# A change to a kernel

A Trainium2 kernel in Tile. Each change is traced through the code before it is run; then its result is given, and at the end why.

## The reference

~~~python
import jax, jax.numpy as jnp
from jax import lax
import numpy as np
D_MODEL = 1024
BATCH = 1
SEQ = 1024
DEPTH = 1
CONV_CH = D_MODEL
CONV_WIDTH = 31
N_HEADS = 16
HEAD_DIM = 64
ATTN_DIM = N_HEADS * HEAD_DIM
DILATION_GROUPS = ((128, 1), (512, 4), (2048, 16))
ATTN_BLOCK = 128
D_FF = 2816
FFN_CONV_WIDTH = 3
EPS = 1e-6
SPLITS = (2 * CONV_CH, 2 * CONV_CH + ATTN_DIM, 2 * CONV_CH + 2 * ATTN_DIM, 2 * CONV_CH + 3 * ATTN_DIM)
IN_COLS = 2 * CONV_CH + 3 * ATTN_DIM + 2 * D_MODEL
kernel_name = "hybrid_conformer_conv_dilated_attn_block"
def rms_norm(x, g):
    xf = x.astype(jnp.float32)
    xf = xf * lax.rsqrt(jnp.mean(xf * xf, axis=-1, keepdims=True) + EPS)
    return (xf * g.astype(jnp.float32)).astype(x.dtype)
def causal_depthwise_conv(u, w, b):
    width, ch = w.shape
    out = lax.conv_general_dilated(
        u, w[:, None, :].astype(u.dtype), window_strides=(1,), padding=[(width - 1, 0)],
        dimension_numbers=('NWC', 'WIO', 'NWC'), feature_group_count=ch)
    return out + b.astype(u.dtype)
def alibi_slopes(n_heads):
    return 2.0 ** (-8.0 * jnp.arange(1, n_heads + 1, dtype=jnp.float32) / n_heads)
def dilated_window_attention(q, k, v, slopes, window, dilation):
    B, S, H, Dh = q.shape
    n_back = window // dilation
    L = S // dilation
    nb = -(-L // ATTN_BLOCK)
    Lp = nb * ATTN_BLOCK
    def to_sub(t):
        t = t.reshape(B, L, dilation, H, Dh).transpose(0, 2, 1, 3, 4).reshape(B * dilation, L, H, Dh)
        t = jnp.pad(t, ((0, 0), (0, Lp - L), (0, 0), (0, 0)))
        return t.reshape(B * dilation, nb, ATTN_BLOCK, H, Dh)
    def with_prev(t):
        prev = jnp.pad(t, ((0, 0), (1, 0), (0, 0), (0, 0), (0, 0)))[:, :-1]
        return jnp.concatenate([prev, t], axis=2)
    qb = to_sub(q)
    kc = with_prev(to_sub(k))
    vc = with_prev(to_sub(v))
    scores = jnp.einsum('nbqhd,nbkhd->nbhqk', qb, kc)
    steps = (jnp.arange(ATTN_BLOCK)[:, None] + ATTN_BLOCK) - jnp.arange(2 * ATTN_BLOCK)[None, :]
    valid = (steps >= 0) & (steps <= n_back)
    first_block = (jnp.arange(nb) == 0)[:, None, None]
    prev_cols = (jnp.arange(2 * ATTN_BLOCK) < ATTN_BLOCK)[None, None, :]
    valid = valid[None] & ~(first_block & prev_cols)
    dist = (steps * dilation).astype(jnp.float32)
    scores = scores - slopes[:, None, None] * dist
    scores = jnp.where(valid[None, :, None], scores, -jnp.inf)
    m = jnp.max(scores, axis=-1, keepdims=True)
    p = jnp.exp(scores - m)
    den = jnp.sum(p, axis=-1)
    o = jnp.einsum('nbhqk,nbkhd->nbqhd', p, vc) / jnp.swapaxes(den, 2, 3)[..., None]
    lse = jnp.swapaxes(m[..., 0] + jnp.log(den), 2, 3)
    def from_sub(t):
        rest = t.shape[3:]
        t = t.reshape(B, dilation, Lp, *rest)[:, :, :L]
        return jnp.swapaxes(t, 1, 2).reshape(B, S, *rest)
    return from_sub(o), from_sub(lse)
def setup_inputs(seed: int = 0) -> dict:
    key = jax.random.key(seed)
    ks = jax.random.split(key, 18)
    f32 = jnp.float32
    def nrm(k, shape, scale):
        return jax.random.normal(k, shape, f32) * scale
    return {
        'x': nrm(ks[0], (BATCH, SEQ, D_MODEL), 1.0),
        'norm1_g': 1.0 + nrm(ks[1], (DEPTH, D_MODEL), 0.1),
        'w_in': nrm(ks[2], (DEPTH, D_MODEL, IN_COLS), D_MODEL ** -0.5),
        'gate_b': nrm(ks[3], (DEPTH, 2 * D_MODEL), 0.02),
        'conv_w': nrm(ks[4], (DEPTH, CONV_WIDTH, CONV_CH), CONV_WIDTH ** -0.5),
        'conv_b': nrm(ks[5], (DEPTH, CONV_CH), 0.02),
        'conv_norm_g': 1.0 + nrm(ks[6], (DEPTH, CONV_CH), 0.1),
        'w_conv_out': nrm(ks[7], (DEPTH, CONV_CH, D_MODEL), CONV_CH ** -0.5),
        'q_norm_g': 1.0 + nrm(ks[8], (DEPTH, HEAD_DIM), 0.1),
        'k_norm_g': 1.0 + nrm(ks[9], (DEPTH, HEAD_DIM), 0.1),
        'w_attn_out': nrm(ks[10], (DEPTH, ATTN_DIM, D_MODEL), ATTN_DIM ** -0.5),
        'w_out': nrm(ks[11], (DEPTH, D_MODEL, D_MODEL), D_MODEL ** -0.5),
        'norm2_g': 1.0 + nrm(ks[12], (DEPTH, D_MODEL), 0.1),
        'w_up': nrm(ks[13], (DEPTH, D_MODEL, 2 * D_FF), D_MODEL ** -0.5),
        'ffn_conv_w': nrm(ks[14], (DEPTH, FFN_CONV_WIDTH, 2 * D_FF), FFN_CONV_WIDTH ** -0.5),
        'ffn_conv_b': nrm(ks[15], (DEPTH, 2 * D_FF), 0.02),
        'w_down': nrm(ks[16], (DEPTH, D_FF, D_MODEL), D_FF ** -0.5),
    }
def reference(x, norm1_g, w_in, gate_b, conv_w, conv_b, conv_norm_g, w_conv_out,
              q_norm_g, k_norm_g, w_attn_out, w_out, norm2_g, w_up, ffn_conv_w,
              ffn_conv_b, w_down):
    B, S, _ = x.shape
    slopes = alibi_slopes(N_HEADS)
    for l in range(DEPTH):
        h = rms_norm(x, norm1_g[l])
        z = h @ w_in[l].astype(h.dtype)
        glu_in, q, k, v, gate_logits = jnp.split(z, SPLITS, axis=-1)
        a_val, a_gate = jnp.split(glu_in, 2, axis=-1)
        a = a_val * jax.nn.sigmoid(a_gate)
        a = causal_depthwise_conv(a, conv_w[l], conv_b[l])
        a = jax.nn.silu(rms_norm(a, conv_norm_g[l]))
        y_a = a @ w_conv_out[l].astype(a.dtype)
        q = rms_norm(q.reshape(B, S, N_HEADS, HEAD_DIM), q_norm_g[l]).astype(jnp.float32) * HEAD_DIM ** -0.5
        k = rms_norm(k.reshape(B, S, N_HEADS, HEAD_DIM), k_norm_g[l]).astype(jnp.float32)
        v = v.reshape(B, S, N_HEADS, HEAD_DIM).astype(jnp.float32)
        outs, lses = [], []
        for window, dilation in DILATION_GROUPS:
            o_g, lse_g = dilated_window_attention(q, k, v, slopes, window, dilation)
            outs.append(o_g)
            lses.append(lse_g)
        mix = jax.nn.softmax(jnp.stack(lses), axis=0)
        o = jnp.einsum('gbsh,gbshd->bshd', mix, jnp.stack(outs))
        o = o.astype(x.dtype).reshape(B, S, ATTN_DIM)
        y_b = o @ w_attn_out[l].astype(o.dtype)
        g = jax.nn.sigmoid(gate_logits + gate_b[l].astype(gate_logits.dtype))
        g_a, g_b = jnp.split(g, 2, axis=-1)
        x = x + (g_a * y_a + g_b * y_b) @ w_out[l].astype(x.dtype)
        h = rms_norm(x, norm2_g[l])
        u = causal_depthwise_conv(h @ w_up[l].astype(h.dtype), ffn_conv_w[l], ffn_conv_b[l])
        u_val, u_gate = jnp.split(u, 2, axis=-1)
        x = x + (jax.nn.silu(u_gate) * u_val) @ w_down[l].astype(x.dtype)
    return x
_drawn_inputs = setup_inputs
def setup_inputs(seed=0):
    import zlib
    import numpy as np
    out = dict(_drawn_inputs(seed))
    spreads = {}
    factors = {'gate_b': 8.0, 'conv_b': 4.126, 'q_norm_g': 4.121, 'k_norm_g': 3.58, 'ffn_conv_b': 4.043}
    for name, (base, spread) in spreads.items():
        noise = np.random.default_rng([zlib.crc32(name.encode()), seed]).standard_normal(out[name].shape)
        drawn = base * np.exp(spread * noise) if base else spread * noise
        out[name] = __import__('jax').numpy.asarray(drawn.astype(out[name].dtype))
    for name, factor in factors.items():
        out[name] = (out[name] * factor).astype(out[name].dtype)
    return out
~~~

## The kernel

This version passes the check below. Parts that the changes do not touch are left out, as marked.

~~~python
import itertools
from collections import deque
from contextlib import ExitStack
import numpy as np
import concourse.bass as bass
import concourse.bacc as bacc
import concourse.tile as tile
from concourse import mybir
from concourse.bass_utils import run_bass_kernel_spmd
from concourse.masks import make_identity
from concourse._compat import with_exitstack
F32 = mybir.dt.float32
F32R = mybir.dt.float32r
AF = mybir.ActivationFunctionType
ALU = mybir.AluOpType
AX = mybir.AxisListType
PSUM = bass.MemoryType.PSUM
DRAM = bass.MemoryType.DRAM
P = 128
D = 1024
T = 1024
KT = D // P
H = 16
DH = 64
DFF = 2816
FT = DFF // P
CW = 31
FW = 3
EPS = 1e-6
LAG = 2
WARM = 7
FRONT = (0, 1, 0, 0, 0, 0, 1, 1)
BEHIND = (0, 1, 0, 2, 2, 0, 1, 1)
BACK = 12
READ = 5
DEEP = 2
NEAR_END = 4
VALUES = 6
COPIES = (-1, 0, 1)
APART = (2, 3, 4, 5, 6)
# ... lines 41 to 47 stand in the diff
C_CB = C_CW + KT * CW
C_CG = C_CB + KT
C_GB = C_CG + KT
C_FW = C_GB + 2 * KT
C_FB = C_FW + 2 * FT * FW
C_QG = C_FB + 2 * FT
C_KG = C_QG + 1
C_N = C_KG + 1
@with_exitstack
def block_kernel(ctx: ExitStack, tc: tile.TileContext, x, xT, x0, g2, pack, mask,
                 w_first, w_ch, w_qkv, w_co, w_ao, w_o, w_up, w_down, out):
    nc = tc.nc
    act, dve, pool, pe, sp = nc.scalar, nc.vector, nc.gpsimd, nc.tensor, nc.sync
    cst = ctx.enter_context(tc.tile_pool(name="cst", bufs=1))
    wp = ctx.enter_context(tc.tile_pool(name="wp", bufs=1))
    psB = ctx.enter_context(tc.tile_pool(name="psB", bufs=4, space=PSUM))
    pairs_cm = tc.tile_pool(name="psA", bufs=2, space=PSUM)
    psA = [pairs_cm.__enter__()]
    dr = ctx.enter_context(tc.tile_pool(name="dr", bufs=1, space=DRAM))
    def big_ps(name):
        return psA[0].tile([P, T], F32, tag="A", name=name)
    def bank_ps(name):
        return psB.tile([P, 512], F32, tag="B", name=name)
    pk = cst.tile([P, C_N], F32, name="pk")
    ident = cst.tile([P, P], F32, name="ident")
    ones = cst.tile([P, P], F32, name="ones")
    mhalf = cst.tile([P, 8], F32, name="mhalf")
    few = cst.tile([P, 8], F32, name="few")
    qkg, warm = few[:, 0:1], few[:, 1:8]
    def split(hi, lo, src):
        act.activation(hi, src, AF.Copy)
        dve.tensor_tensor(out=lo, in0=src, in1=hi.bitcast(F32), op=ALU.subtract)
    def stage(src, name):
        raw = wp.tile([P, 1024], F32, tag="raw", bufs=4, name=f"raw_{name}")
        sp.dma_start(raw.rearrange("p (a b) -> p a b", a=src.shape[1]) if len(src.shape) == 3 else raw, src)
        return raw
    def wsplit(src, name):
        hi = wp.tile([P, 1024], F32R, tag="whi", bufs=4, name=f"hi_{name}")[:, : src.shape[1]]
        lo = wp.tile([P, 1024], F32R, tag="wlo", bufs=4, name=f"lo_{name}")[:, : src.shape[1]]
        split(hi, lo, src)
        return hi, lo
    def wpiece(src, name, raw=None):
        raw = stage(src, name) if raw is None else raw
# ... lines 91 to 107 left out
        for half in range(2):
# ... lines 109 to 111 left out
        half, c0 = tt // 4, (tt % 4) * P
# ... lines 113 to 131 left out
    dq, dk = ([dr.tile([P, 2, 4, T], F32R, name=f"{n}{i}") for i in range(2)] for n in ("dq", "dk"))
    dv = [dr.tile([T, 8, P], F32R, name=f"dv{i}") for i in range(2)]
    db12 = [dr.tile([P, 4, 512], F32R, name=f"db12_{i}") for i in range(2)]
    dgate = [dr.tile([P, T], F32, name=f"dgate{i}") for i in range(16)]
    da = dr.tile([P, KT, T], F32, name="da")
    dya = [dr.tile([P, T], F32, name=f"dya{i}") for i in range(8)]
    do_ = dr.tile([KT, 2, P, T], F32, name="do")
    dff = [dr.tile([P, T], F32, name=f"dff{i}") for i in range(FT)]
# ... lines 140 to 144 left out
    count = [0, 0, 0]
    marks = [0, 0]
    def ask_piece(hi, lo, src):
        pieces.append((hi, lo, src, count[2]))
        count[0] += 1
    half_done, highs = [], []
    def piece_low():
        while half_done:
            hi, lo, src = half_done.pop(0)
            dve.tensor_tensor(out=lo, in0=src, in1=hi.bitcast(F32), op=ALU.subtract)
            count[1] += 1
    def piece_high(age=0):
        if pieces and count[2] - pieces[0][3] >= age:
            hi, lo, src, _ = pieces.popleft()
            highs.append(act.activation(hi, src, AF.Copy))
            half_done.append((hi, lo, src))
# ... lines 161 to 164 left out
    def side_steps(hT, da, firsts, seconds):
# ... lines 166 to 174 left out
        def ask_conv(half, k):
# ... lines 176 to 178 left out
            marks[half] = count[0]
        def gate(c, half):
            def go(w):
# ... lines 182 to 189 left out
                for _ in range(KT - 1):
                    yield next(steps)
                next(steps)
# ... lines 193 to 196 left out
            uses.append((w_ch[16 + c], f"gt{c}", go))
        def conv_out(c, half):
            def go(w):
# ... lines 200 to 203 left out
                for _ in range(KT - 1):
                    yield next(steps)
                next(steps)
# ... lines 207 to 210 left out
            uses.append((w_co[c], f"co{c}", go))
        for half in (1, 0):
            for c in firsts:
                gate(c, half)
        for half in range(2):
# ... lines 216 to 226 left out
        for i, (_, n, go) in enumerate(uses):
            while len(got) < min(len(keys), keys.index(n) + 3):
# ... lines 229 to 232 left out
                got[keys[k]] = w, count[0]
# ... lines 234 to 236 left out
            while count[1] < need:
                one_piece()
            yield from go(w)
    def load_split(dst, src, half, name, ks=range(0, KT, 2)):
# ... lines 241 to 254 left out
    p1_cm = tc.tile_pool(name="ph1", bufs=1)
    p1 = p1_cm.__enter__()
    if True:
        def room(n, a):
            t = pT.tile([P, 2048], F32, tag=f"{n}{a}", name=f"room_{n}{a}")
            return [t[:, 0:1024], t[:, 1024:2048]]
        rooms = [t for n, a in (("t1", 0), ("t1", 1), ("t2", 0), ("t2", 1)) for t in room(n, a)]
        rooms4 = room("t4", 1)
        g1c = p1.tile([P, KT], F32, name="g1c")
        bias2 = p1.tile([P, KT], F32, name="bias2")
        xt_ = [[rooms4[i - 2] if i > 1 and not half else
                p1.tile([P, CW - 1 + T], F32, tag="apad", bufs=9, name=f"xT{half}_{i}") for i in range(4)]
               for half in range(2)]
        xts = [[t[:, 0 if i or half else KT :][:, 0:T].rearrange("p (a b) -> p a b", a=2) for i, t in enumerate(ts)]
# ... lines 269 to 271 left out
        of_piece = lambda ts, k: ts[k // 2][:, k % 2 * 512 : k % 2 * 512 + 512]
        raw0 = [wp.tile([P, 1024], F32, tag="raw", bufs=4, name=f"raw_gv{n}") for n in range(4)]
        def first_weights(k):
            for i, c in enumerate(sides(k)):
                sp.dma_start(of_piece(raw0, k)[:, c],
                             w_first[k].rearrange("p c -> (p c)").rearrange("(i p c) -> i p c", i=len(sides(k)), p=P)[i])
        for k in range(KT):
            if k:
                sp.dma_start(xk(0, k), xT[0, k])
            else:
                sp.dma_start(xt_[0][0][:, 0 : KT + 512], x0)
            first_weights(k)
        xn = [None] * 8
        def natural(tt):
            xn[tt] = rooms[tt - 2] if tt > 1 else p1.tile([P, CW - 1 + T], F32, tag="apad", bufs=9, name=f"xn_{tt}")[:, 0:T]
            return sp.dma_start(xn[tt], x[tt * P : (tt + 1) * P, :])
        for tt in range(4, 8):
            natural(tt)
        for i in range(4):
            sp.dma_start(xts[1][i], xT[1, 2 * i : 2 * i + 2].rearrange("k p t -> p k t"))
        for tt in range(2):
            natural(tt)
        pool.memset(ones, 1.0)
        make_identity(nc, ident)
        pool.memset(mhalf, -0.5)
        pool.tensor_copy(g1c, xt_[0][0][:, 0:KT])
        hT = hb_tiles(hb1, "hT")
        st1 = p1.tile([P, 2, 8], F32, name="st1")
        fr = p1.tile([P, 8], F32R, name="fr")
        ones_r = p1.tile([P, P], F32R, name="ones_r")
        def squares(tt):
            act.activation(xn[tt], xn[tt], AF.Square, accum_out=st1[:, 0, tt : tt + 1])
        def factors(half):
            c = slice(half * 4, half * 4 + 4)
            rstd_of(st1[:, 1, c], st1[:, 0, c], D, st1[:, 0, c])
        def spread(half):
            ps = bank_ps(f"psr_{half}")
            for i, dg in enumerate(dgs[half]):
                pe.matmul(ps, ones_r, dg, start=(i == 0), stop=(i == 1))
            return ps
# ... lines 312 to 318 stand in the diff
                                  in1=f.unsqueeze(2).to_broadcast([P, 4, P]), op=ALU.mult)
            dve.tensor_scalar(fr[:, c], st1[:, 1, c], 1.0, None, op0=ALU.mult)
            diagonal(dgs[half][0], fr[:, c].bitcast(F32))
            dve.tensor_tensor(out=st1[:, 1, c], in0=st1[:, 1, c], in1=fr[:, c].bitcast(F32), op=ALU.subtract)
            diagonal(dgs[half][1], st1[:, 1, c])
        rows = [None, None]
        def high(half, k, scale=None):
            kw = {} if scale is None else {"scale": scale}
            act.activation(hT[0][half][:, k, :], xk(half, k), AF.Copy, **kw)
        def raw_high(k):
            if k:
                high(0, k, g1c[:, k : k + 1])
            else:
                dve.tensor_scalar(hT[0][0][:, 0, :], xk(0, 0), xt_[0][0][:, 0:1], 1.0, op0=ALU.mult, op1=ALU.mult)
        def raw_low(k):
            dve.scalar_tensor_tensor(out=hT[1][0][:, k, :], in0=xk(0, k), scalar=g1c[:, k : k + 1],
                                     in1=hT[0][0][:, k, :].bitcast(F32), op0=ALU.mult, op1=ALU.subtract)
        def normed(half, k):
            dve.scalar_tensor_tensor(out=xk(half, k), in0=xk(half, k), scalar=g1c[:, k : k + 1],
                                     in1=rows[half], op0=ALU.mult, op1=ALU.mult)
        def low(half, k):
            return dve.tensor_tensor(out=hT[1][half][:, k, :], in0=xk(half, k), in1=hT[0][half][:, k, :].bitcast(F32),
                              op=ALU.subtract)
        wfirst = [[wp.tile([P, 1024], F32R, tag=t, bufs=4, name=f"{t}_gv{n}") for n in range(4)] for t in ("whi", "wlo")]
        def first_split(k):
            raw, hi, lo = (of_piece(t, k) for t in (raw0, *wfirst))
            for c in sides(k):
                act.activation(hi[:, c], raw[:, c], AF.Copy)
                dve.tensor_tensor(out=lo[:, c], in0=raw[:, c], in1=hi[:, c].bitcast(F32), op=ALU.subtract)
        glu0 = {}
        def pair(c, half, ks, passes, which):
            o = glu0[c, half][which]
            at = slice((2 * c + which) * P, (2 * c + which + 1) * P)
            for k in ks:
                for wa, ha in passes:
                    pe.matmul(o, of_piece(wfirst[wa], k)[:, at], hT[ha][half][:, k, :],
# ... lines 355 to 362 stand in the diff
            if half == 0:
                padded(c)
            a = apad[c][:, :, 15 + half * 256 : 15 + half * 256 + 256]
            g, v = glu0.pop((c, half))
            sg = rooms[6 + half][:, c * 512 : c * 512 + 512]
            if raw:
                dve.tensor_tensor(out=sg, in0=g, in1=rows[half], op=ALU.mult)
                act.activation(sg, sg, AF.Sigmoid)
                dve.tensor_tensor(out=a, in0=turns(v), in1=turns(rows[half]), op=ALU.mult)
                dve.tensor_tensor(out=a, in0=a, in1=turns(sg), op=ALU.mult)
            else:
                act.activation(sg, g, AF.Sigmoid)
                dve.tensor_tensor(out=a, in0=turns(v), in1=turns(sg), op=ALU.mult)
        def banks(c, half, big):
            if big:
                t = big_ps(f"glu_{c}_{half}")
                glu0[c, half] = t[:, 0:512], t[:, 512:1024]
            else:
                glu0[c, half] = [bank_ps(f"glu{n}_{c}_{half}") for n in "gv"]
        ENG = mybir.EngineType
        HH, HL, LH = ((0, 0),), ((0, 1),), ((1, 0),)
        a, b = range(4), range(4, 8)
        with tc.manual_schedule(engines={ENG.Activation, ENG.DVE, ENG.PE}):
            early = bank_ps("early")
            for _ in range(WARM):
                pe.matmul(early[:, 0:P], ones, ones, start=True, stop=True)
            act.activation(bias2, ones[:, 0:KT], AF.Copy)
            act.activation(ones_r, ones, AF.Copy)
            for k in range(KT):
                raw_high(k)
                raw_low(k)
                first_split(k)
            for c in range(2):
                banks(c, 0, True)
            for tt in range(4, 8):
                squares(tt)
            factors(1)
            diagonals(1)
            for k in range(KT):
# ... lines 402 to 427 left out
            pair(1, 1, a, HH + HL + LH, 0)
            spread0 = spread(0)
            rows[0] = p1.tile([P, T], F32, tag="sqacc", bufs=1, name="rb")[:, 0:512]
            act.activation(rows[0], spread0, AF.Copy)
            pair(1, 1, b, HH + HL + LH, 0)
            glu0[1, 1].append(bank_ps("gluv_1_1"))
            pair(1, 1, range(8), HH + HL + LH, 1)
            for c in range(2):
                gated(c, 0, True)
            gated(0, 1, False)
            normed(0, 0)
            for k in range(KT):
                high(0, k)
                if k < 7:
                    normed(0, k + 1)
                settled1 = low(0, k)
                if k == 0:
                    w2 = [wpiece(w_ch[10], "g2", raw2[0])]
                elif k == 2:
                    w2.append(wpiece(w_ch[2], "v2", raw2[1]))
                elif k == 4:
                    gated(1, 1, False)
        behind_norm = ctx.enter_context(ExitStack())
        behind_norm.enter_context(tc.issue_after(settled1.ins))
        dve.tensor_tensor(out=qkg, in0=pk[:, C_QG : C_QG + 1], in1=pk[:, C_KG : C_KG + 1], op=ALU.mult)
        dve.tensor_scalar(qkg, qkg, DH ** -0.5, None, op0=ALU.mult)
        behind_norm.close()
        for i in range(2):
            spill(db12[i], hT[i][1][:, 0:4, :])
        sqacc = p1.tile([P, T], F32, tag="sqacc", bufs=1, name="sqacc")
        taps = pk[:, C_CW : C_CW + KT * CW].rearrange("p (c j) -> p c j", c=KT)
        both = p1.tile([P, KT, 16], F32, name="both")
        conv_acc = []
        def conv_steps():
            dve.tensor_copy(both[:, :, 0:1], taps[:, :, 0:1])
            dve.tensor_tensor(out=both[:, :, 1:16], in0=taps[:, :, 2:31:2], in1=taps[:, :, 1:30:2], op=ALU.add)
            dve.tensor_scalar(bias2, pk[:, C_CB : C_CB + KT], 2.0, None, op0=ALU.mult)
            made = {}
            def begin(c):
# ... lines 467 to 488 stand in the diff
                dve.tensor_tensor(out=acc[:, 512:], in0=s_, in1=acc[:, 0:512], op=ALU.subtract)
                yield
# ... lines 491 to 506 stand in the diff
                    yield from join(7)
# ... lines 508 to 521 stand in the diff
                s_ = bank_ps(f"conv_s_{c}")
                made[c].append(s_)
# ... lines 524 to 534 stand in the diff
                    if i == 9 and c:
                        add_squares(c - 1)
# ... lines 537 to 545 stand in the diff
                next(steps, None)
        def conv_factors():
            pss = bank_ps("pss")
            for tt in range(8):
                pe.matmul(pss[:, tt : tt + 1], sqacc[:, tt * P : (tt + 1) * P], ones[:, 0:1], start=True, stop=True)
            rs8 = p1.tile([P, 8], F32, name="crs8")
            cs8 = p1.tile([P, 8], F32, name="css8")
# ... lines 553 to 559 stand in the diff
                if tt % 4 == 0:
                    psr = bank_ps(f"psr_{tt}")
# ... lines 562 to 571 stand in the diff
        left = [[hT[a][0][:, 4 * i : 4 * i + 4] for a in range(2)] for i in range(2)]
        b12 = [hT[a][1][:, 0:4] for a in range(2)]
        b22 = [hT[a][1][:, 4:8] for a in range(2)]
        sub, add = ALU.subtract, ALU.add
        tt_ = lambda o, a, b, op: dve.tensor_tensor(out=o, in0=a, in1=b, op=op)
        def token_sums(i):
            r11, r21, r12, r22 = (xts[half][2 * k + i] for half in range(2) for k in range(2))
            tt_(r11, r12, r11, sub)
            tt_(r12, r22, r12, sub)
            tt_(r22, r22, r11, sub)
        def token_form(n, i):
            src = xts[n == "t3" or n != "t1"][(n in ("t2", "t4")) * 2 + i]
            if n != "t3" and n not in form:
                form[n] = [pT.tile([P, 4, 512], F32R, tag=f"{n}{a}", name=f"g{n}{a}") for a in range(2)]
            dst = b12 if n == "t3" else form[n]
            split(*(t[:, 2 * i : 2 * i + 2] for t in dst), src)
        form = {}
        N = len(PAIRS)
        raws = [{} for _ in PAIRS]
        pw = [{} for _ in PAIRS]
        def load(n, which):
            raws[n][which] = stage(w_ch[PAIRS[n][which]], f"g{which}_{n}")
        def sums(n):
            v, g = raws[n][0], raws[n][1]
            s = raws[n][2] = wp.tile([P, 1024], F32, tag="raw", bufs=4, name=f"gs_{n}")
            (v0, v1), (g0, g1), (s0, s1) = ((t[:, 0:512], t[:, 512:]) for t in (v, g, s))
            tt_(s0, g0, g1, add)
            tt_(s1, s0, v0, sub)
            tt_(g0, v0, g0, sub)
            tt_(v1, v1, s1, sub)
        def parts(n, which, name):
            src = raws[n][which] if which != "s4" else raws[n][0][:, 512:]
            pw[n][name] = [four(t) for t in wsplit(src, f"{name}_{n}")]
        def pair_first(n):
            xz[n] = big_ps(f"gx_{n}")
            for i in range(2):
                product(xz[n][:, i * 512 : i * 512 + 512], *(t[:, 4 * i : 4 * i + 4] for t in pw[n]["v"]), *left[i], True)
        def begun(n):
            c11[n] = cst.tile([P, 512], F32, tag="f2", bufs=2, name=f"c11_{n}")
# ... lines 611 to 616 left out
        half_of = lambda c, half: apad[c][:, :, 15 + half * 256 : 15 + half * 256 + 256]
# ... lines 618 to 620 left out
        with tc.issue_after(settled1.ins), tc.manual_schedule(engines=hand):
# ... lines 622 to 646 left out
            pq = p1.tile([P, CW - 1 + T], F32, tag="apad", bufs=9, name="pq")
            c12, p5 = pq[:, 0:512], pq[:, 512:1024]
# ... lines 649 to 723 left out
        def qkv_head(ch, tt, ps):
# ... lines 725 to 734 left out
            act.activation(sq, ps, AF.Square)
# ... lines 736 to 741 left out
        def qkv_tail(ch, tt, qn):
            kind, g8 = ch % 3, ch // 3
            pt = psQ.tile([P, 512], F32, tag="T", bufs=1, name=f"qt_{ch}_{tt}")
# ... lines 745 to 769 left out
        def head_sums(n):
# ... lines 771 to 781 left out
            act.activation(sq, ps, AF.Square)
            dve.tensor_reduce(out=ss, in_=sq.rearrange("p (h d) -> p h d", h=8), axis=AX.X, op=ALU.add)
            rstd_of(rs, ss, DH, ss)
            sums_[n] = rs
        def head_norm(n):
            if n not in sums_:
                return
            psv = banks_[n].rearrange("p (h d) -> p h d", h=8)
            qn = norms_[n] = p1a.tile([P, 512], F32, tag="qn", bufs=3, name=f"qn_{n}")
            for h in range(8):
                act.activation(qn[:, h * DH : h * DH + DH], psv[:, h, :], AF.Copy, scale=sums_[n][:, h : h + 1])
        def head_turn(n):
            if n not in norms_:
                return
            (ch, tt), qn = divmod(n, 8), norms_[n]
            qkv_tail(ch, tt, qn)
        with tc.manual_schedule(engines=hand):
            wnow = [qkv_piece(0, j) for j in range(4)]
            for n in range(last):
                ch, tt = divmod(n, 8)
                kind, g8 = ch % 3, ch // 3
                if tt == 0 and n:
                    wnow = wnext
                if tt == 2 and ch < 5:
                    k2, g2_ = (ch + 1) % 3, (ch + 1) // 3
                    wqkv.append([stage(w_qkv[k2 * 2 + g2_, :, 2 * j : 2 * j + 2, :], f"qkv{ch + 1}_{j}") for j in range(4)])
                banks_[n] = psQ.tile([P, 512], F32, tag="Q", bufs=3, name=f"qkv_{ch}_{tt}")
                last_v = gemm_tok(banks_[n], hT, wnow, tt)
                if tt == 7 and ch < 5:
                    wnext = []
                    for j in range(3):
                        wnext.append(qkv_piece(ch + 1, j))
                    head_norm(n - 1)
                    conv(2)
                    wnext.append(qkv_piece(ch + 1, 3))
                    head_sums(n)
                else:
                    head_norm(n - 1)
                    conv(400 if n == TAIL_AT else CONV_V if kind == 2 else CONV_Q)
                    if n == TAIL_AT + 1:
                        rs8 = conv_factors()
                    if n == TAIL_AT + 2:
                        conv_spread(rs8)
                    head_sums(n)
                    if n > TAIL_AT + 2:
                        for c in range(4) if n == TAIL_AT + 3 else range(4, 8) if n == TAIL_AT + 4 else ():
                            conv_result(c)
                head_turn(n - 2)
        queued = []
        def head(h):
            hp, r, g8 = h // 2, (h % 2) * DH, h // 8
            q = p2.tile([P, T], F32R, tag="q", bufs=2, name=f"q_{h}")
            kk = p2.tile([P, 2, T], F32R, tag="kk", bufs=2, name=f"kk_{h}")
            m = p2.tile([P, 640], F32, tag="m", bufs=2, name=f"m_{h}")
            fetch(q, dq[g8].rearrange("p s c t -> (p s) c t")[2 * r : 2 * r + P, hp % 4, :])
            for s in range(2):
                fetch(kk[s:P:2], dk[g8][r : r + DH, :, hp % 4, :])
            queued[:] = [sp.dma_start(m, mask[h])]
            return q, kk[:, 0], kk[:, 1], m
        act.activation(warm, mhalf[:, 0:7], AF.Exp)
        p1a_cm.__exit__(None, None, None)
        p1_cm.__exit__(None, None, None)
        p2_cm = tc.tile_pool(name="ph2", bufs=1, reuse_waits="tile")
        p2 = p2_cm.__enter__()
        tiles = {0: head(0)}
    psQ_cm.__exit__(None, None, None)
    psH_cm = tc.tile_pool(name="psH", bufs=1, space=PSUM, reuse_waits="tile")
    psH = psH_cm.__enter__()
    p2b_cm = tc.tile_pool(name="ph2b", bufs=1, side="right", reuse_waits="tile")
    p2b = p2b_cm.__enter__()
    if True:
        gates = side_steps(hT, da, (), LATE)
        vals = {}
        laid = {}
        def ready2(tag, shape, dt, bufs, name):
            return laid.pop(tag) if tag in laid else p2b.tile(shape, dt, tag=tag, bufs=bufs, name=name)
        def values(h):
            v = p2b.tile([P, 8, P], F32R, tag="v", bufs=2, name=f"v_{h}")
            fetch(v, dv[h // 8].rearrange("(t p) h d -> p h t d", p=P)[:, h % 8])
            vf = p2b.tile([P, 4, P], F32R, tag="vf", bufs=2, name=f"vf_{h}")
            fetch(vf, dv[h // 8][0:512].rearrange("(j r) h d -> j h r d", r=4)[:, h % 8])
            vals[h] = v, vf
        lowest = lambda i: 0 if i < 4 else 3 if i == 4 else 4
        fourth_of = lambda t, r: t.rearrange("p (j r) -> p r j", r=4)[:, r]
        by_fourth = lambda t: t.rearrange("p (i a r) -> p i r a", r=4, a=32)
        far_q = p2b.tile([P, 512], F32R, name="far_q")
        far_k = p2b.tile([P, 4, 2, P], F32R, name="far_k")
        def by_residue(h, n):
            t = tiles[h][0][:, 512:] if n == 0 else tiles[h][n][:, 0:512]
# ... lines 871 to 878 left out
        def score_bank(at, name):
            return (psH.tile([P, 512], F32, tag="S", name=name) if at % 2 else
                    psH.tile([P, T], F32, tag="A", name=name)[:, 0:512])
        def score(h, tiles, units):
            q, kh, kl, m = tiles
            made = []
            if units == ("far",):
                return score_far(h, m)
            s = score_bank(at_[0], f"s_{h}_{units[0]}")
# ... lines 888 to 890 left out
            for i in units:
# ... lines 892 to 897 left out
                made.append((s[:, c], m[:, 512 - c.stop + c.start : 512], *pts[h, i]))
            for sc, mc, pt, st in made:
                least(pt, sc, mc, st[:, 0:1])
            return [u[2:] for u in made]
        def score_far(h, m):
            s = psH.tile([P, T], F32, tag="A", name=f"s_{h}_far").rearrange("p (r a j) -> p r a j", r=4, a=2)
# ... lines 904 to 947 left out
        def flip(h, half, group):
# ... lines 949 to 954 left out
            if group == ("far",):
                for r in range(4):
                    turn(r, pts[h, "far", r][0])
                    uses.append((("far", r), slice(r * P, (r + 1) * P)))
                c = slice(0, 512)
            else:
                used = []
                for kt in group:
# ... lines 963 to 968 left out
                    uses.append(((kt, slice((q0 - 4 * half) * P, (q1 - 4 * half) * P)), cols))
                    used.append(cols)
# ... lines 971 to 999 left out
        def fill(n):
            for _ in range(n):
                next(gates, None)
        hb2, o_sums, o_highs, settled_o = [], [], [], []
        def o_fetch(half, k):
            cs = slice(half * 512, half * 512 + 512)
            part = lambda i: do_[k : k + 2, i, :, cs].rearrange("k p t -> p k t")
            raw = stage(part(0), f"o_{half}{k}").rearrange("p (a b) -> p a b", a=2)
            hi, lo = (oT[i][half][:, k : k + 2, :] for i in range(2))
            fetch(lo, part(1))
            return raw, hi, lo
        def o_step(new):
            if o_highs:
                raw, hi, lo = o_highs.pop()
                settled_o.append(dve.tensor_tensor(out=lo, in0=raw, in1=hi.bitcast(F32), op=ALU.subtract))
            if o_sums:
                raw, hi, lo = o_sums.pop()
                act.activation(hi, raw, AF.Copy)
                o_highs.append((raw, hi, lo))
            if new:
                raw, hi, lo = new.pop(0)
                dve.tensor_tensor(out=raw, in0=raw, in1=lo.bitcast(F32), op=ALU.add)
                o_sums.append((raw, hi, lo))
# ... lines 1023 to 1025 left out
        late, done = [], None
        for tag, n, dt, bufs in (("pf", 512, F32, 2), ("p7", 512, F32, 2), ("p6", 384, F32, 2), ("p45", 512, F32, 2),
                                 ("p3", 512, F32, 2), ("p2", 384, F32, 2), ("p1", 256, F32, 2), ("p0", 128, F32, 2),
# ... lines 1029 to 1031 left out
        with tc.manual_schedule(engines={ENG.Activation, ENG.DVE, ENG.PE, ENG.Pool}):
# ... lines 1033 to 1035 left out
            for at in range(len(slots) + BACK + 1):
                count[2] += 1
# ... lines 1038 to 1040 left out
                if cur is not None:
# ... lines 1042 to 1056 left out
                for n, soon in enumerate(COPIES):
                    if at == 0 and soon < 0 or cur is not None and (at - soon) % 8 == 0 and at - soon < len(slots):
                        by_residue((at - soon) // 8 if at else 0, n)
                flips = []
                if BACK <= at < len(slots) + BACK:
                    fh, fhalf, fn = slots[at - BACK]
                    if FLIPS[fhalf][fn]:
                        flips.append(flip(fh, fhalf, FLIPS[fhalf][fn]))
                pend.append(flips)
                while len(pend) > (DEEP if at < len(slots) + NEAR_END else 1):
                    for w in pend.pop(0):
                        done = weigh(*w) or done
                late = []
                if done is not None:
                    result(*done)
                    done = None
# ... lines 1073 to 1077 left out
                if cur is not None and half == 0:
# ... lines 1079 to 1082 left out
                if at == len(slots):
                    p2_cm.__exit__(None, None, None)
                    hb2.append(ctx.enter_context(tc.tile_pool(name="hb2a", bufs=1, reuse_waits="tile")))
# ... lines 1086 to 1089 left out
                if at == len(slots) + BACK - 4:
                    heads.append(o_fetch(0, KT - 2))
# ... lines 1092 to 1104 left out
    hb2.append(ctx.enter_context(tc.tile_pool(name="hb2b", bufs=1, reuse_waits="tile")))
# ... lines 1106 to 1109 left out
    if True:
        for a in range(2):
            oT[a].append(hb2_tile([P, KT, 512], F32R, f"hb{a}1", f"oT{a}1"))
# ... lines 1113 to 1121 left out
        def merge(c, w, half, between=None):
# ... lines 1123 to 1135 left out
            with ExitStack() as behind:
                if between is not None:
# ... lines 1138 to 1143 left out
        def wo_piece(j, i, behind=None):
# ... lines 1145 to 1149 left out
            if behind is not None:
# ... lines 1151 to 1162 left out
        with ExitStack() as behind:
            wo_first.append(wo_piece(0, 2, behind))
            merged = merge(7, ws[3], 1, lambda b: wo_first.append(wo_piece(0, 3, b)))
# ... lines 1166 to 1197 left out
        def transpose_raw(src, tt):
            th, c0 = tt // 4, (tt % 4) * P
            wide = big_ps(f"tq_{tt}") if tt < 6 else None
            for kh in range(2):
                ps = bank_ps(f"tq_{tt}_{kh}") if wide is None else wide[:, kh * 512 : kh * 512 + 512]
                for j in range(4):
                    pe.transpose(ps[:, j * P : (j + 1) * P], src[:, 2 * kh, j * P : (j + 1) * P], ident)
                if wide is None:
                    act.activation(raws[th][:, kh, :, c0 : c0 + P], ps.rearrange("p (a b) -> p a b", a=4), AF.Copy)
            if wide is not None:
# ... lines 1208 to 1220 left out
        def wo_add(j, tt, x2, ps):
            dve.tensor_tensor(out=x2[:, j], in0=ps, in1=x2[:, j], op=ALU.add)
            sp.dma_start(dx2[tt][:, j * 512 : j * 512 + 512], x2[:, j])
            act.activation(ps, x2[:, j], AF.Square, accum_out=ss2[:, tt, j : j + 1])
# ... lines 1225 to 1242 left out
        for tt in range(4):
# ... lines 1244 to 1246 left out
            tails.append((x2, tt))
# ... lines 1248 to 1285 left out
        sub, add = ALU.subtract, ALU.add
# ... lines 1287 to 1291 left out
        with tc.manual_schedule(engines={ENG.Activation, ENG.DVE, ENG.PE}):
# ... lines 1293 to 1382 left out
            u0 = hb2_tile([P, 4, T], F32, tag="hb00", name="u_0")
# ... lines 1384 to 1393 left out
    if True:
        def up_end(f, u):
            for part in range(2):
                src, acc = u[:, part], u[:, 2 + part]
                ci = part * FT + f
                w = lambda j: pk[:, C_FW + ci * FW + j : C_FW + ci * FW + j + 1]
                act.activation(acc, src, AF.Identity, bias=pk[:, C_FB + ci : C_FB + ci + 1], scale=w(2))
                for d in (1, 2):
                    dve.scalar_tensor_tensor(out=acc[:, d:], in0=src[:, : T - d], scalar=w(2 - d), in1=acc[:, d:],
# ... lines 1403 to 1407 left out
        def up_rest(f, xz, sw, gw, s4):
            u = hb2_tile([P, 4, T], F32, tag=f"hb{f % 2}0", name=f"u_{f}")
# ... lines 1410 to 1432 left out
        def wload(k, j, fs, pl):
            raw = pl.tile([P, G * 512], F32, tag="raw" if pl is wp else "wr", bufs=4,
# ... lines 1435 to 1439 left out
        for f in range(FT):
            if f == FT - 1:
                for a, fs in enumerate(groups[:2]):
                    e = hb2_tile([P, 4, 1024], F32R, tag=f"hb{a}1", name=f"early{a}")
                    rooms.append(e[:, 3])
                    rooms0.append(e[:, 0])
# ... lines 1446 to 1448 left out
                    early.append((e[:, 1], e[:, 2]))
# ... lines 1450 to 1452 left out
            with tc.issue_after(settled.ins), tc.issue_after(formed.ins):
# ... lines 1454 to 1457 left out
                if f == 1:
                    ready.append((xz2,) + up_sums(2, stage(w_up[2], "uv2")))
                elif 2 < f + 1 < FT:
                    v, w = up_weights(f + 1)
                    ready.append((up_first(f + 1, w),) + up_sums(f + 1, v))
        p4_cm.__exit__(None, None, None)
        p4r_cm.__exit__(None, None, None)
    with tc.tile_pool(name="ph5", bufs=1, reuse_waits="tile") as p5_:
# ... lines 1466 to 1469 left out
        def gload(k, half, fs, dst=None):
            raw = dst if dst is not None else p5_.tile([P, G * 512], F32, tag="gr", bufs=4, name=f"gr{k}{half}_{fs[0]}")
# ... lines 1472 to 1480 left out
        def mac(banks, g, w, nf, start, stop, only=None, cols=slice(0, 512)):
            (gh, gl), (wh, wl) = g, w
            for n in range(4) if only is None else only:
# ... lines 1484 to 1489 left out
        sub, add = ALU.subtract, ALU.add
# ... lines 1491 to 1499 left out
        for fs in groups:
            if fs not in groups[:2]:
                w = wload(0, 0, fs, wp)
            elif fs is groups[1]:
                rs11 = [residual(0, n, 0) for n in range(4)]
            with tc.issue_after((last_u if fs is groups[-2] else copied).ins) if fs in groups[2:] else ExitStack():
                g = early.pop(0) if early else gsplit(gload(0, 0, fs), f"b11_{fs[0]}")
                first2.append((g, rooms0 if fs is groups[0] else rooms if fs is groups[1] else wsplit(w, f"a11_{fs[0]}")))
            if fs is groups[1]:
# ... lines 1509 to 1516 left out
            elif fs is not groups[0]:
                mac(X, *first2[-1], len(fs), False, fs is groups[-1])
        def emit(o, half, n, j, cols=slice(0, 512), queue=sp):
# ... lines 1520 to 1529 left out
        def part(n, fs):
            a, b = fs[0] * 512, (fs[-1] + 1) * 512
            return kept[n][0][:, a:b] if b <= SP else kept[n][1][:, a - SP : b - SP]
        for fs in groups:
            s2, t2 = part("s2", fs), part("t2", fs)
            first, last = fs is groups[0], fs is groups[-1]
# ... lines 1536 to 1546 left out
        for fs in groups:
            s2, t2 = part("s2", fs), part("t2", fs)
            first, last = fs is groups[0], fs is groups[-1]
# ... lines 1550 to 1566 left out
        for fs in groups:
            s2, t2 = part("s2", fs), part("t2", fs)
            first, last = fs is groups[0], fs is groups[-1]
# ... lines 1570 to 1580 left out
            if fs in groups[-2:]:
                ends.append((p2, p4, len(fs), last))
# ... lines 1583 to 1598 left out
        for banks, cols, queue in ((X, left, act), ([None] * 3 + [Y[0]], right, sp)):
            for i, (p2, p4, nf, last) in enumerate(ends):
                mac(banks, *p4, nf, i == 0 and cols is right, last, [3], cols)
# ... lines 1602 to 1604 left out
def _mask():
    def logs(dist, left=None):
        cnt = ((dist <= 128).astype(np.int64) + ((dist % 4 == 0) & (dist <= 512)) + (dist % 16 == 0)) * (dist >= 0)
        if left is not None:
# ... lines 1609 to 1616 left out
def _layout(a):
# ... lines 1618 to 1621 left out
    per = lambda v: v.reshape(-1, P).T
    pack = np.concatenate([
        a["conv_w"][0].reshape(CW, KT, P).transpose(2, 1, 0).reshape(P, -1),
# ... lines 1625 to 1649 left out
def kernel(**inputs):
# ... lines 1651 to 1654 left out
    out = nc.dram_tensor("out", (T, D), F32, kind="ExternalOutput").ap()
# ... lines 1656 to 1658 left out
    return r.results[0]["out"].reshape(1, T, D)
~~~

## The check

Each version is built for the chip and then run in the instruction-level simulator with its race detector on. The run must end, and the outputs must be finite and agree with the reference within bounds. A version can fail by a data race, a semaphore race, a deadlock, NaN or inf, wrong values, a read of memory that it has not written, or a refusal by the build. The simulator fills memory that was never written with NaN and refuses most reads of bytes that still belong to an earlier tile. Tile gives a tile its slot at its first write; tiles of one tag take their slots in the order in which the code first writes them, while other ready work may be reordered; a deadlock over slots is found when the kernel is built. The race detector takes semaphore waits and drains, with what follows from them, as order. Queue order serves between TensorE's matmuls and transposes, except in the row-tile case below; on another engine it does not order a compute instruction's write after an earlier compute instruction's read, whatever the distance. It also counts as data races, when nothing orders them, two engines on one PSUM bank and 32-partition quadrant, reads included; two matmuls from different row tiles of one tiling mode into one bank and quadrant; and two Pool instructions in which different Q7 cores both read or both write the same 16 partitions, the cores being counted from each operand's start partition. A wait on an engine's compute instruction covers its earlier compute instructions. Most reads of SBUF or PSUM bytes last written under another tensor's name are refused, padding included.

## Change 1, to the kernel above

~~~diff
--- before.py
+++ after.py
@@ -41,7 +41,7 @@
 START = (1, 1, 1, 1, 0, 0, 0, 0, 0, 0, 0, 0)
 TAIL = (1, 1)
 LATE = (12, 13, 14, 15)
-CONV_Q, CONV_V, TAIL_AT = 6, 7, 41
+CONV_Q, CONV_V, TAIL_AT = 3, 4, 36
 GLU = (3, 4, 5, 6, 7)
 PAIRS = tuple((8 + c, c) for c in GLU) + tuple((16 + i, 17 + i) for i in range(0, 12, 2))
 C_CW = 0
@@ -312,7 +312,7 @@
         dgs = {}
         def diagonals(half):
             c = slice(4 * half, 4 * half + 4)
-            dgs[half] = [p1.tile([P, 527], F32R, tag="csum", bufs=2, name=f"dg_{half}")[:, 0:512],
+            dgs[half] = [p1.tile([P, 527], F32R, tag="csum", bufs=1, name=f"dg_{half}")[:, 0:512],
                          p1.tile([P, T], F32R, tag="sqacc", bufs=1, name=f"dgl_{half}")[:, 0:512]]
             def diagonal(out, f):
                 dve.tensor_tensor(out=out.rearrange("p (a b) -> p a b", a=4), in0=ident.unsqueeze(1).to_broadcast([P, 4, P]),
@@ -355,8 +355,10 @@
                               start=(k == 0 and (wa, ha) == (0, 0)), stop=(k == 7 and (wa, ha) == (1, 0)))
         apad = []
         turns = lambda t: t.rearrange("p (m s) -> p s m", s=2)
+        apad_room = []
         def padded(c):
             a = p1.tile([P, CW - 1 + T], F32, tag="apad", bufs=9, name=f"apad_{c}")
+            apad_room.append(a)
             apad.append(a.rearrange("p (s m) -> p s m", s=2))
             pool.memset(apad[c][:, :, 0:15], 0.0)
         def gated(c, half, raw):
@@ -467,22 +469,20 @@
                 ze, zo = apad[c][:, 0], apad[c][:, 1]
                 e = bank_ps(f"conv_e_{c}")
                 o = p1.tile([P, 513], F32, tag="codd", bufs=2, name=f"codd_{c}")
-                z = p1.tile([P, 527], F32, tag="csum", bufs=2, name=f"csum_{c}")
-                pool.tensor_tensor(out=z, in0=ze, in1=zo, op=ALU.add)
                 act.activation(o, zo[:, 0:513], AF.Copy, scale=taps[:, c, 1:2])
                 act.activation(e, ze[:, 0:512], AF.Identity, bias=pk[:, C_CB + c : C_CB + c + 1],
                                scale=taps[:, c, 0:1])
-                made[c] = [e, o, z]
+                made[c] = [e, o, None]
             def tap(c, out_, src, i, w):
                 dve.scalar_tensor_tensor(out=out_, in0=src[:, i : i + 512], scalar=w, in1=out_, op0=ALU.mult, op1=ALU.add)
             def odd(c, i):
                 o, zo = made[c][1], apad[c][:, 1]
-                part = p1.tile([P, 513], F32, tag="cpart", bufs=2, name=f"cpart_{c}_{i}")
+                part = p1.tile([P, 513], F32, tag="cpart", bufs=3, name=f"cpart_{c}_{i}")
                 act.activation(part, zo[:, i : i + 513], AF.Copy, scale=taps[:, c, 2 * i + 1 : 2 * i + 2])
                 pool.tensor_tensor(out=o, in0=o, in1=part, op=ALU.add)
             def join(c):
-                e, o, z, s_ = made[c]
-                acc = p1.tile([P, CW - 1 + T], F32, tag="apad", bufs=9, name=f"cacc_{c}")[:, 0:T]
+                e, o, _, s_ = made[c]
+                acc = apad_room[c][:, 0:T]
                 dve.tensor_tensor(out=acc[:, 0:512], in0=e, in1=o[:, 0:512], op=ALU.add)
                 yield
                 pool.tensor_tensor(out=o[:, 0:512], in0=o[:, 0:512], in1=o[:, 1:513], op=ALU.subtract)
@@ -491,16 +491,18 @@
                 pool.tensor_tensor(out=acc[:, 512:], in0=acc[:, 512:], in1=o[:, 0:512], op=ALU.add)
                 conv_acc.append(acc)
             def squares(c):
-                acc, o, z = conv_acc[c], made[c][1], made[c][2]
+                acc, o = conv_acc[c], made[c][1]
                 if c == 0:
                     act.activation(sqacc, acc, AF.Square)
                 else:
                     act.activation(o[:, 0:512], acc[:, 0:512], AF.Square)
-                    act.activation(z[:, 0:512], acc[:, 512:], AF.Square)
+                    part = p1.tile([P, 513], F32, tag="cpart", bufs=3, name=f"csq_{c}")[:, 0:512]
+                    act.activation(part, acc[:, 512:], AF.Square)
+                    made[c].append(part)
             def add_squares(c):
                 if c:
                     pool.tensor_tensor(out=sqacc[:, 0:512], in0=sqacc[:, 0:512], in1=made[c][1][:, 0:512], op=ALU.add)
-                    pool.tensor_tensor(out=sqacc[:, 512:], in0=sqacc[:, 512:], in1=made[c][2][:, 0:512], op=ALU.add)
+                    pool.tensor_tensor(out=sqacc[:, 512:], in0=sqacc[:, 512:], in1=made[c][-1], op=ALU.add)
             begin(0)
             for c in range(9):
                 if c == 8:
@@ -508,14 +510,20 @@
                     squares(7)
                     add_squares(7)
                     return
-                e, o, z = made[c]
+                e, o, _ = made[c]
                 ze = apad[c][:, 0]
+                z = p1.tile([P, 527], F32, tag="csum", bufs=1, name=f"csum_{c}")
+                pool.tensor_tensor(out=z, in0=ze, in1=apad[c][:, 1], op=ALU.add)
+                done = itertools.count()
                 odds = iter(range(1, 15))
+                def step():
+                    if next(done) % 2 == 0:
+                        for n in itertools.islice(odds, 1):
+                            odd(c, n)
                 even = lambda i: tap(c, e, ze, i, taps[:, c, 2 * i : 2 * i + 1])
                 for i in range(1, 4):
                     even(i)
-                    for n in itertools.islice(odds, i % 2):
-                        odd(c, n)
+                    step()
                     yield
                 if c:
                     yield from join(c - 1)
@@ -524,11 +532,11 @@
                 act.activation(s_, z[:, 0:512], AF.Identity, bias=bias2[:, c : c + 1], scale=both[:, c, 0:1])
                 for i in range(4, 16):
                     even(i)
-                    for n in itertools.islice(odds, 1):
-                        odd(c, n)
+                    step()
                     yield
                     if i > 4:
                         tap(c, s_, z, i - 4, both[:, c, i - 4 : i - 3])
+                        step()
                         yield
                     if i == 7 and c:
                         squares(c - 1)
@@ -537,9 +545,11 @@
                         del made[c - 1]
                 for i in range(12, 16):
                     tap(c, s_, z, i, both[:, c, i : i + 1])
+                    step()
                     if i == 12 and c < 7:
                         begin(c + 1)
                     yield
+                assert next(odds, None) is None
         steps = conv_steps()
         def conv(n):
             for _ in range(n):
@@ -553,7 +563,8 @@
             rstd_of(rs8, pss[:, 0:8], D, cs8)
             return rs8
         def conv_spread(rs8):
-            dgs = p1.tile([P, CW - 1 + T], F32, tag="apad", bufs=9, name="dgs")[:, 0:T].rearrange("p (a b) -> p a b", a=8)
+            room = pq[:, 0:T]
+            dgs = room.rearrange("p (a b) -> p a b", a=8)
             dve.tensor_tensor(out=dgs, in0=ident.unsqueeze(1).to_broadcast([P, 8, P]),
                               in1=rs8.unsqueeze(2).to_broadcast([P, 8, P]), op=ALU.mult)
             for tt in range(8):
@@ -562,10 +573,11 @@
                 pe.matmul(psr[:, (tt % 4) * P : (tt % 4 + 1) * P], ones, dgs[:, tt, :], start=True, stop=True)
                 if tt % 4 == 3:
                     dve.tensor_copy(sqacc[:, (tt // 4) * 512 : (tt // 4) * 512 + 512], psr)
+            conv_acc.append(room)
         def conv_result(c):
             ct = conv_acc[c]
             dve.tensor_tensor(out=ct, in0=ct, in1=sqacc, op=ALU.mult)
-            ordered = conv_acc[c - 1] if c else p1.tile([P, CW - 1 + T], F32, tag="apad", bufs=9, name=f"ca_{c}")[:, 0:T]
+            ordered = conv_acc[c - 1]
             act.activation(turns(ordered), ct.rearrange("p (s m) -> p s m", s=2), AF.Silu,
                            scale=pk[:, C_CG + c : C_CG + c + 1])
             act.dma_start(da[:, c, :], ordered)
~~~

### Trace

1. The diff, hunk by hunk.
- Constants: `CONV_Q, CONV_V, TAIL_AT` go from 6, 7, 41 to 3, 4, 36.
- `diagonals`: tag `csum` drops from 2 slots to 1.
- `padded`: `apad_room` keeps the unrearranged [P, 1054] tile.
- `begin`, `odd`, `join`: `csum_{c}` leaves `begin`, `cpart` gets 3 slots, and `acc` becomes `apad_room[c][:, 0:T]`.
- `squares`, `add_squares`: the second square goes to a `cpart` tile `csq_{c}`, found as `made[c][-1]`.
- Main loop of `conv_steps`: `z` is made at the start of chunk c, and odd taps go through `step()` with an assert at the end.
- `conv_spread`: `dgs` uses `pq[:, 0:T]`, and `room` is appended to `conv_acc`.
- `conv_result`: `ordered = conv_acc[c - 1]` for every c.

2. Space. `csum` loses one slot of 527 * 4 = 2108 bytes and `cpart` gains one of 513 * 4 = 2052 bytes. The total in `p1` falls slightly. Tag `apad` keeps `bufs=9`: eight padded chunks and `pq` make nine.

3. `csum` with one slot. Can `dg_0` be written while `dg_1` is live? It waits for `spread(1)`, which reads both `dg_1` and `dgl_1`. `dgl_0` in the one-slot tag `sqacc` already waits on that same reader, only a few DVE operations later in `diagonals(0)`. The operations between write `fr[:, 0:4]`, `dg_0` and `st1[:, 1, 0:4]`, none of which `spread(1)` needs. The earlier wait therefore adds no cycle. `csum_0` then follows the last reader of `dg_0`, `spread0`.

4. `z` of chunk c. `csum_{c}` is first written when the generator resumes after chunk c-1's yield at i = 15, whose `tap(c, s_, z, 15, ...)` is the last read of the former `z`. The whole 527 columns are written by the Pool addition before `act.activation(s_, z[:, 0:512], ...)` reads them. The slot turns over in program order.

5. Odd taps. Do all fourteen get issued? Steps per chunk: 3 for i = 1..3; 12 after `even` and 11 after `tap` for i = 4..15; 4 for i = 12..15. That is 30, numbered 0 to 29. Even numbers issue one: 0 gives odd 1, 2 gives odd 2, and 26 gives odd 14, in the trip i = 12 of the last loop. Steps 28 and 29 find none left, so the assert holds.

6. In-place `acc`. `join(c - 1)` runs in chunk c after i = 3. By then all reads of `apad[c-1]` have been issued: the two activations of `begin`, `even` up to 15, odd 14 at step 26, and the Pool sum for `z`. The last `cpart` activation of that chunk reads `zo` under the same tile name, so Tile tracks the write after read. The new name is only a view, so no foreign bytes are read.

7. `made` unpacking. `e, o, _ = made[c]` finds three entries; `s_` is appended afterwards; `join` unpacks four; `squares` appends the fifth only after `join`. For c = 7 the order is `join(7)`, `squares(7)`, `add_squares(7)`. For c = 0, `squares` takes `sqacc` and `add_squares` does nothing. Every unpack matches.

8. `cpart` with 3 slots. `csq_{c-1}` is written after i = 7 and read after i = 9. Between them are two trips of two steps, four steps, hence two odds. Live slots are `csq` and two odd parts; the next odd comes after `add_squares`. Three slots suffice, and no tile waits on a reader later in the code.

9. Conv steps by `n`. Yields per chunk are 30, plus 2 for each `join` of chunks 0 to 7: 8 * 30 + 8 * 2 = 256. `conv(400 if n == TAIL_AT ...)` takes any remainder, since 400 exceeds 256. The convolution is complete at n = 36.

10. The branch for each special n, with `ch, tt = divmod(n, 8)`.
- n = 36: (4, 4), `else`, conv flush.
- n = 37: (4, 5), `else`, `rs8 = conv_factors()`.
- n = 38: (4, 6), `else`, `conv_spread(rs8)`.
- n = 39 = `TAIL_AT + 3`: (4, 7). Here `if tt == 7 and ch < 5` is true. That branch holds the `qkv_piece` calls, `head_norm`, `conv(2)` and `head_sums`, and nothing else.
- n = 40 = `TAIL_AT + 4`: (5, 0), `else`, `conv_result` for `range(4, 8)`.

The call for `range(4) if n == TAIL_AT + 3` stands only inside the `else`. With the old 41 the values were 41 to 45, all in ch = 5 with tt 1 to 5, so the branch never interfered. Now `conv_result(0)` to `conv_result(3)` are never called.

11. What depends on them? The only printed write of the DRAM tile is `act.dma_start(da[:, c, :], ordered)`. It runs for c = 4..7, so `da[:, 0:4, :]` receives nothing. `da` is passed to `side_steps`, whose convolution output product needs all KT chunks. No printed line supplies chunks 0 to 3 otherwise. The load of `da` for that product reads never-written DRAM, which the simulator fills with NaN.

12. `conv_result` and `conv_spread` otherwise. `conv_acc[-1]` for c = 0 would be `room`, appended after chunk 7, but that call never comes. For c = 4, `ordered = conv_acc[3]` overwrites a finished accumulator that has never been normalised or stored. `dgs` in `pq` is written under the same tile name before the matmuls read it, and reads of `c12` and `p5` are tracked on that tile.

13. Weighing. Slots, steps and the in-place accumulators hold. The skipped `range(4)` call follows from integer arithmetic and is certain on every schedule: half of `da` is read without ever being written. The forecast is a read of unwritten memory, which would otherwise show as NaN in the output.

Verdict before the run: it reads memory that it has not written, or goes out of bounds (chance of passing: 4 in 100).

### Result

The version produced NaN or inf.

~~~text
NonfiniteError: da_98 has 131072 nan elements, 100%
~~~

## Trying a fix

Steps 10 and 11 found this: `da_98` is the tile `da`, and 131072 = 128 * 1024 elements fit one chunk, or half of two, wholly unwritten. The repair issues `conv_result(0)` to `conv_result(3)` at `n` = 39 too; moving the calls behind both branches keeps `TAIL_AT` at 36.

~~~diff
--- before.py
+++ after.py
@@ -836,7 +836,7 @@
                         conv_spread(rs8)
                     head_sums(n)
-                    if n > TAIL_AT + 2:
-                        for c in range(4) if n == TAIL_AT + 3 else range(4, 8) if n == TAIL_AT + 4 else ():
-                            conv_result(c)
+                if n > TAIL_AT + 2:
+                    for c in range(4) if n == TAIL_AT + 3 else range(4, 8) if n == TAIL_AT + 4 else ():
+                        conv_result(c)
                 head_turn(n - 2)
         queued = []
~~~

At 39 chunks 0 to 3 and at 40 chunks 4 to 7 are stored, so all eight chunks of `da` are written. `conv_result(0)` now really uses `conv_acc[-1]`, which is `room` in `pq`, since nine entries stand there after `conv_spread`; its matmul readers are tracked. Each later chunk overwrites an accumulator already consumed. No tile or slot is added. The remaining risk is a fault in the in-place accumulators that the NaN hid. Chance of passing: 87 in 100.

The patched version passed the check.

The run confirms the cause: with the calls behind both branches, the finite check and the value check pass. It does not show which read `da_98` stood for, and the patched version was not run on a chip. The patch cures the fault and gives up no part of the change. Another place is `TAIL_AT` itself: 40 keeps all five indices in the `else`, but gives up the 36 of the change and was not run. The other hunks passed together and were not tested alone.

## Why change 1 failed

The deciding rule is that work tied to `n == TAIL_AT + 3` is done only if that `n` reaches the branch that holds the test. It comes from `if tt == 7 and ch < 5` and the new `TAIL_AT`. Before the change, 41 put the call at n = 44, which is (5, 4), in the `else`.

A chip would be harmed (not run): by the code, nothing normalises or stores the four chunks, so it would use whatever DRAM held.

The trace in hindsight. The cause was right, but the kind of failure named was not quite the one reported: the last step forecast "a read of unwritten memory, which would otherwise show as NaN in the output", while the check reported NaN on `da_98` itself. Step 10 decided it, and step 11 traced it to `da`. The recount agrees: 3 + 12 + 11 + 4 = 30 steps, 256 yields, odd 14 at step 26, two odds between `csq` and its reader.

Step 11 rested on a left-out load of `da`, in the body of `ask_conv`; the message fits a read of the unwritten part of `da`. Step 3 rested on the left-out place of `spread(1)`. It also put the write of `fr[:, 0:4]` between the two waits; that write comes before the first write of `dg_0`, which does not change the step's conclusion. The patched version, which keeps the `csum`, `cpart` and in-place `acc` changes, supports steps 3 to 8 in the simulator only.

To carry over. When a change moves a constant that triggers work at a given loop index, take `divmod` of every derived index and check which branch it lands in, so that each triggered call is still reached.
